# A change to a kernel

A Trainium2 kernel in Tile for eight cores. Each change is traced through the code before it is run; then its result is given, and at the end why.

## The inputs

From the reference program:

~~~python
D_MODEL = 1024
BATCH = 1
SEQ = 256
DEPTH = 2
GRID_W = 64
CTX_LEN = 256
HEAD_DIM = 64
N_HEADS_A = 8
N_KV_A = 2
N_HEADS_B = 8
N_KV_B = 2
BRANCH_WIDTH = 512
CONV_K = 3
WINDOW = 128
Q_BLOCK = 128
N_BRANCH = 3
N_EXPERTS = 16
EXPERT_HIDDEN = 1024
CAPACITY_FACTOR = 2
ROPE_BASE = 10000.0
EPS = 1e-6
NEG_INF = -1e30
KV_A = N_KV_A * HEAD_DIM
KV_B = N_KV_B * HEAD_DIM
KV_END = 2 * KV_A + 2 * KV_B
OFF_QA = KV_END
OFF_QB = OFF_QA + N_HEADS_A * HEAD_DIM
OFF_CONV = OFF_QB + N_HEADS_B * HEAD_DIM
OFF_GATE = OFF_CONV + 3 * BRANCH_WIDTH
PROJ_WIDTH = OFF_GATE + N_BRANCH * D_MODEL
kernel_name = "hybrid_parallel_gqa_window_shortconv_ecmoe_dit"
_drawn_inputs = setup_float32
def setup_float32(seed: int = 0) -> dict:
    key = jax.random.key(0)
    ks = jax.random.split(key, 22)
    D = D_MODEL
    def nrm(k, shape, scale):
        return jax.random.normal(k, shape, jnp.float32) * scale
    return {
        "x": nrm(ks[0], (BATCH, SEQ, D), 1.0),
        "c": nrm(ks[1], (BATCH, D), 1.0),
        "ctx": nrm(ks[2], (BATCH, CTX_LEN, D), 1.0),
        "c_ctx": nrm(ks[3], (D,), 1.0),
        "w_ada": nrm(ks[4], (DEPTH, D, 6 * D), 0.5 * D ** -0.5),
        "b_ada": nrm(ks[5], (DEPTH, 6 * D), 0.02),
        "g_mix": 1.0 + nrm(ks[6], (DEPTH, D), 0.02),
        "g_ffn": 1.0 + nrm(ks[7], (DEPTH, D), 0.02),
        "w_in": nrm(ks[8], (DEPTH, D, PROJ_WIDTH), D ** -0.5),
        "qg_a": 1.0 + nrm(ks[9], (DEPTH, HEAD_DIM), 0.02),
        "kg_a": 1.0 + nrm(ks[10], (DEPTH, HEAD_DIM), 0.02),
        "qg_b": 1.0 + nrm(ks[11], (DEPTH, HEAD_DIM), 0.02),
        "kg_b": 1.0 + nrm(ks[12], (DEPTH, HEAD_DIM), 0.02),
        "sink_b": nrm(ks[13], (DEPTH, N_HEADS_B), 0.5),
        "conv_w": nrm(ks[14], (DEPTH, CONV_K, BRANCH_WIDTH), CONV_K ** -0.5),
        "w_branch": nrm(ks[15], (DEPTH, N_BRANCH, BRANCH_WIDTH, D), BRANCH_WIDTH ** -0.5),
        "w_out": nrm(ks[16], (DEPTH, D, D), D ** -0.5),
        "w_router": nrm(ks[17], (DEPTH, D, N_EXPERTS), D ** -0.5),
        "w_e_gate": nrm(ks[18], (DEPTH, N_EXPERTS, D, EXPERT_HIDDEN), D ** -0.5),
        "w_e_up": nrm(ks[19], (DEPTH, N_EXPERTS, D, EXPERT_HIDDEN), D ** -0.5),
        "w_e_down": nrm(ks[20], (DEPTH, N_EXPERTS, EXPERT_HIDDEN, D), EXPERT_HIDDEN ** -0.5),
    }
def setup_float32(seed=0):
    import zlib
    import numpy as np
    out = dict(_drawn_inputs(seed))
    spreads = {}
    factors = {'ctx': 2.706,
     'g_mix': 4.532,
     'g_ffn': 6.314,
     'qg_a': 22.165,
     'kg_a': 23.655,
     'qg_b': 27.698,
     'kg_b': 31.77,
     'sink_b': 8.0}
    for name, (base, spread) in spreads.items():
        noise = np.random.default_rng([zlib.crc32(name.encode()), seed]).standard_normal(out[name].shape)
        drawn = base * np.exp(spread * noise) if base else spread * noise
        out[name] = __import__('jax').numpy.asarray(drawn.astype(out[name].dtype))
    for name, factor in factors.items():
        out[name] = (out[name] * factor).astype(out[name].dtype)
    return out
def setup_inputs():
    return {k: jnp.asarray(v).astype(jnp.bfloat16) for k, v in setup_float32(0).items()}
~~~

## The kernel

This version passes the check below. Parts that the changes do not touch are left out, as marked.

~~~python
import ml_dtypes
import numpy as np
import concourse.bass as bass
from concourse import mybir
BF = mybir.dt.bfloat16
F16 = mybir.dt.float16
F32 = mybir.dt.float32
ALU = mybir.AluOpType
ACT = mybir.ActivationFunctionType
AX = mybir.AxisListType
EIGHT = ("core_a", "core_b", "hbm")
EPS = 1e-6
NEG = -1e30
LNEXP = "natural_log_exp_and_others"
NSLOT = 12
NSEM = 31
INFLIGHT = 4.0
R0 = 28.0
R1 = 22.0
RELEASE = ((2.3, 2.3, 1.5, 2.3), (2.3, 1.5, 0.7, 2.3))
def CONV_ENG(nc):
    return nc.vector
def input_shard_spec():
    return {
        "x": (None, None, EIGHT),
        "ctx": (None, None, EIGHT),
        "c": (None, EIGHT),
        "c_ctx": (EIGHT,),
        "w_ada": (None, EIGHT, None),
        "g_mix": (None, EIGHT),
        "g_ffn": (None, EIGHT),
        "conv_w": (None, None, EIGHT),
        "w_router": (None, EIGHT, None),
        "w_e_gate": (None, EIGHT, None, None),
        "w_e_up": (None, EIGHT, None, None),
        "w_e_down": (None, EIGHT, None, None),
    }
def _tables():
    t = {}
    eye = np.eye(128, dtype=np.float32)
    blk = np.zeros((128, 128), np.float32)
    blk[:64, :64] = 4.0
    blk[64:, 64:] = 4.0
    rot = np.zeros((128, 128), np.float32)
    for h in range(2):
        for i in range(32):
            rot[h * 64 + 32 + i, h * 64 + i] = -1.0
            rot[h * 64 + i, h * 64 + 32 + i] = 1.0
    inv = 10000.0 ** (-np.arange(16, dtype=np.float32) / 16)
    tok = np.arange(256)
    ang = np.concatenate([(tok // 64)[:, None] * inv, (tok % 64)[:, None] * inv], -1).astype(np.float32)
    fi = np.arange(128) % 32
    cos, sin = np.cos(ang).T[fi], np.sin(ang).T[fi]
    jr = np.tile((np.arange(128) % 32 + 1)[None], (128, 1))
    t["t16"] = np.concatenate([eye, blk, rot, cos, sin, jr, np.tile(np.eye(64), (2, 2))], 1).astype(np.float16)
    q = np.arange(256)[:, None]
    k = np.arange(256)[None]
    m = np.where(np.abs(q - k) <= 128, 0.0, NEG).astype(np.float32).reshape(2, 128, 256)
    m = m.transpose(1, 0, 2).reshape(128, 512)
    t["maskb"] = np.stack([np.zeros_like(m), m]).astype(ml_dtypes.bfloat16)
    t["idb"] = eye.astype(ml_dtypes.bfloat16)
    e0 = np.zeros((32, 8, 128), np.float32)
    e1 = np.zeros((32, 8, 128), np.float32)
    for c in range(8):
        for e in range(2):
            for j in range(32):
                for st in range(2):
                    e0[st * 16 + 2 * c + e, c, st * 64 + e * 32 + j] = 1.0
                    e1[2 * c + e, c, st * 64 + e * 32 + j] = 1.0
    t["sel"] = np.concatenate([e0, e1[:, :, 0:128]], 1).astype(np.float16)
    pc = np.zeros((8, 128, 387), np.float32)
    pc[4:, :, 0] = 1.0
    pc[:4, :, 1] = NEG
    pc[:, :, 2] = np.arange(128) % 32 + 1
    pc[:, :32, 3:131] = e0.transpose(1, 0, 2)
    pc[:, :32, 131:259] = e1.transpose(1, 0, 2)
    pc[:, :, 259:387] = eye
    t["pc"] = pc
    return t
def kernel(tc, ins, outs):
    nc = tc.nc
    V, S, G, PE, SY = nc.vector, nc.scalar, nc.gpsimd, nc.tensor, nc.sync
    T = {k: nc.inline_tensor(v, name="tab_" + k) for k, v in _tables().items()}
    pid = nc.sync.partition_id()
    pida = nc.scalar.partition_id()
    ET = mybir.EngineType
    with (
        tc.sbuf_pool(name="per", bufs=1) as per,
        tc.sbuf_pool(name="wx", bufs=NSLOT) as wxp,
        tc.sbuf_pool(name="ww", bufs=1) as wwp,
        tc.sbuf_pool(name="wk", bufs=1) as wk,
        tc.psum_pool(name="ps", bufs=1) as pp,
        tc.manual_schedule(engines={ET.Activation, ET.SP, ET.PE}),
    ):
        def bank(shape, dt=F32):
            return pp.tile(shape, dt, name="bk", tag="bk", bufs=6)
        def lbank(shape, dt=F32):
            return pp.tile(shape, dt, name="lo", tag="lo", bufs=2)
        def P(shape, dt, name):
            return per.tile(shape, dt, name=name)
        paced = []
        DEP = mybir.DependencyInfo(mybir.DependencyClass.Sync, mybir.DependencyReason.DATA)
        hold = []
        bulk = []
        def release(us, after=None):
            if after is not None:
                hold.append(after)
            while bulk and us > 0:
                cost, fn = bulk.pop(0)
                fn()
                us -= cost
        def later(out, in_, cost):
            bulk.append((cost, lambda: wdma(out, in_, cost)))
        def wdma(out, in_, cost=0.79):
            i = SY.dma_start(out=out, in_=in_)
            left = INFLIGHT
            for prev, c in reversed(paced):
                left -= c
                if left < 0:
                    tc.add_manual_dep(i.ins, prev.ins.name, DEP, reason="pace")
                    break
            paced.append((i, cost))
            while hold:
                tc.add_manual_dep(i.ins, hold.pop().ins.name, DEP, reason="hold")
            return i
        cT = P([128, 2], BF, "cT")
        S.dma_start(out=cT[:, 0:1], in_=ins["c"].rearrange("a d -> d a"))
        SY.dma_start(out=cT[:, 1:2], in_=ins["c_ctx"][:].unsqueeze(1))
        identb = P([128, 128], BF, "identb")
        S.dma_start(out=identb[:], in_=T["idb"][:, :])
        identb = identb[:]
        S.preload_act_table_set("exp_and_others")
        wa = []
        for l in range(2):
            wa.append([wxp.tile([128, 4096], BF, name="wa", tag="wx"), wxp.tile([128, 4096], BF, name="wa", tag="wx")])
        def wac(l, m):
            return wa[l][m // 32][:, (m % 32) * 128:(m % 32 + 1) * 128]
        xin = wk.tile([128, 4, 128], BF, name="xin", tag="mg")
        SY.dma_start(out=xin[:, 0:2, :], in_=ins["x"][0].rearrange("(i p) d -> p i d", p=128))
# ... lines 140 to 147 left out
        def alloc_mixer(l):
            w = {}
            w["q"] = wwp.tile([128, 8, 128], BF, name="wq")
            w["k"] = wwp.tile([128, 8, 64], BF, name="wkk")
            w["v"] = wwp.tile([128, 8, 64], BF, name="wv")
            w["cv"] = wwp.tile([128, 3, 8, 64], BF, name="wcv")
            w["g"] = wwp.tile([128, 3, 8, 128], BF, name="wg")
            w["b"] = wwp.tile([128, 2, 4, 128], BF, name="wb")
            w["c"] = wwp.tile([128, 8, 128], BF, name="wc")
            w["o"] = wwp.tile([128, 8, 128], BF, name="wo")
            return w
        def mixer_qkv(l, w, f):
            wl = w_in[l].rearrange("(k p) f -> p k f", p=128)
            kc = (pid // 4) * 256 + ((pid // 2) % 2) * 64
            f(w["q"][:], wl[:, :, bass.ds(512 + pid * 128, 128)], 1.46)
            f(w["k"][:], wl[:, :, bass.ds(kc, 64)], 0.73)
            f(w["v"][:], wl[:, :, bass.ds(kc + 128, 64)], 0.73)
        def mixer_rest(l, w):
            wl = w_in[l].rearrange("(k p) f -> p k f", p=128)
            for j in (1, 2, 0):
                later(w["cv"][:, j], wl[:, :, bass.ds(1536 + 512 * j + pid * 64, 64)], 0.73)
            for j in (2, 0, 1):
                later(w["g"][:, j], wl[:, :, bass.ds(3072 + 1024 * j + pid * 128, 128)], 1.46)
            wb = ins["w_branch"][l]
            for hf in range(2):
                later(w["c"][hf * 64:(hf + 1) * 64], wb[2].rearrange("(R p) f -> p R f", p=64)[:, :, bass.ds(pid * 128, 128)], 0.73)
            for j in range(2):
                later(w["b"][:, j], wb[j].rearrange("(R p) f -> p R f", p=128)[:, :, bass.ds(pid * 128, 128)], 0.73)
            later(w["o"][:], ins["w_out"][l].rearrange("(R p) f -> p R f", p=128)[:, :, bass.ds(pid * 128, 128)], 1.46)
# ... lines 177 to 188 left out
        def gain_loads():
            for qi, (na, nb) in enumerate((("qg_a", "qg_b"), ("kg_a", "kg_b"))):
                for bi, nm in enumerate((na, nb)):
                    G.dma_start(out=gains[:, bi, qi, :], in_=ins[nm].rearrange("l d -> d l"))
        def small_loads():
            SY.dma_start(out=pc[:], in_=T["pc"][bass.ds(pid, 1)].squeeze(0))
            SY.dma_start(out=t16[:], in_=T["t16"][:, :])
        pidg = nc.gpsimd.partition_id()
        def late_loads():
            G.dma_start(out=mask[:], in_=T["maskb"][bass.ds(pidg // 4, 1)].squeeze(0).rearrange("p (a b) -> p a b", a=2))
            G.dma_start(out=sinkr[:], in_=ins["sink_b"].rearrange("l (g h) -> g l h", h=2)[bass.ds(pidg % 4, 1)].broadcast_to([128, 2, 2]))
            for hf in range(2):
                G.dma_start(out=cvw[hf * 64:(hf + 1) * 64], in_=ins["conv_w"].rearrange("l j d -> d l j"))
            G.dma_start(out=gml[:, :, 1], in_=ins["g_ffn"].rearrange("l d -> d l"))
            G.dma_start(out=wr[:], in_=ins["w_router"].rearrange("l d e -> d l e"))
            G.dma_start(out=selt[:], in_=T["sel"][:, :, :])
        gain_loads()
        def load_ada():
            for l, i, c0 in ((0, 0, 2048), (0, 1, 4096), (1, 0, 0), (1, 0, 2048), (1, 1, 4096)):
                for h in range(2):
                    o = c0 % 4096 + h * 1024
                    later(wa[l][i][:, o:o + 1024], ins["w_ada"][l][:, c0 + h * 1024:c0 + (h + 1) * 1024], 0.78)
# ... lines 211 to 220 left out
        shr = P([128, 8, 2, 3], F32, "shr")
        ss8 = P([8, 512], F32, "ss8")
        xbuf = P([128, 8, 512], F16, "xbuf")
        obuf = P([128, 8, 512], F16, "obuf")
        cbuf = P([128, 8, 256], F16, "cbuf")
        mbuf = P([128, 8, 512], F16, "mbuf")
        lbuf = cbuf[:].rearrange("p R f -> p (R f)").bitcast(F32)
        ybuf = obuf[:].rearrange("p R f -> p (R f)")[:, 0:1024].rearrange("p (R f) -> p R f", R=8)
        def r8(t, n):
            return t[:, 0:8 * n].rearrange("p (R f) -> p R f", R=8)
        lall = [r8(lbuf, 100), r8(lbuf, 50)]
        x2all = [xbuf[:], r8(xbuf[:].rearrange("p R f -> p (R f)"), 256)]
        fall = mbuf[:, 0:4].rearrange("p R f -> p (R f)").bitcast(BF).rearrange("p (i R d) -> p i R d", i=2, R=8)
        shared = [mA, mB, shr, ss8, xbuf, obuf, cbuf, mbuf]
        with tc.collective(replica_groups=[list(range(8))], shared_outs=[b[:] for b in shared], sems=NSEM) as cc:
            sems = iter(cc.sems)
            def xchg(dst, src, **kw):
                s = next(sems)
                cc.remote_dma_broadcast_einops(dst, src, remote_sem=s, **kw)
                cc.wait_inc(s, 16, acquire=[dst])
            tc2 = P([128, 2], F32, "tc2")
            S.activation(tc2[:], cT[:], ACT.Tanh, scale=0.5)
            S.preload_act_table_set(LNEXP)
            xres = P([128, 512], F32, "xres")
            bx = bank([128, 512], BF)
            for tt in range(4):
                PE.transpose(bx[:, tt * 128:(tt + 1) * 128], xin[:, tt, :], identb)
            for p in range(2):
                V.tensor_copy(xres[:, p * 256:(p + 1) * 256], bx[:, p * 256:(p + 1) * 256])
            def send_ss(a, b_):
                n = b_ - a
                sq = wk.tile([128, 256], BF, name="sq", tag="sq1", bufs=2)
                S.activation(sq[:, 0:n], xres[:, a:b_], ACT.Square)
                send_ss2(a, b_, sq)
            def send_ss2(a, b_, sq):
                n = b_ - a
                bs = bank([128, 512])
                PE.matmul(bs[0:1, 0:n], onesb[:], sq[:, 0:n], start=True, stop=True)
                ssp = wk.tile([1, 256], F32, name="ssp", tag="ssp")
                i = S.copy(ssp[:, 0:n], bs[0:1, 0:n])
                xchg(ss8[:, a:b_], ssp[:, 0:n], repeat="R p f -> S (R p) f")
                return i
            def send_x(l, a, b_):
                xg = wk.tile([128, 256], F16, name="xg", tag="xg", bufs=2)
                xi = V.tensor_scalar(out=xg[:, 0:b_ - a], in0=xres[:, a:b_], scalar1=g1[:, l, a // 256:a // 256 + 1], scalar2=None, op0=ALU.mult)
                xchg(xbuf[:, :, a:b_], xg[:, 0:b_ - a], repeat="R p f -> S p R f")
                return xi
            send_ss(0, 256)
            send_ss(256, 512)
            si = P([128, 2], F32, "si")
            V.scalar_tensor_tensor(out=si[:], in0=tc2[:], scalar=1.0, in1=cT[:], op0=ALU.add, op1=ALU.mult)
            V.tensor_scalar(out=si[:], in0=si[:], scalar1=0.5, scalar2=None, op0=ALU.mult)
            s4 = P([128, 4], F16, "s4")
            V.tensor_copy(s4[:, 0:2], si[:])
            V.tensor_tensor(out=s4[:, 2:4], in0=si[:], in1=s4[:, 0:2], op=ALU.subtract)
            b = bank([128, 16, 4])
            for m in range(16):
                PE.matmul(b[:, m, :], wac(0, m), s4[:], start=True, stop=True)
            pA = P([128, 16, 4], F32, "pA")
            pAi = V.tensor_copy(pA[:], b[:])
            xchg(mA[:], pA[:].rearrange("p (v s) c -> p v s c", s=8), rearrange="R p v S c -> S p R v c")
            mod = P([128, 12, 2], F32, "mod")
            def fold(dst, src, nv, v0):
                t = wk.tile([128, 10, 2], F32, name="foldt", tag="foldt")
                V.tensor_reduce(out=t[:, 0:nv, :], in_=src[:].rearrange("p R v (h c) -> p v c R h", h=2), axis=AX.XY, op=ALU.add)
                V.tensor_tensor(out=dst, in0=t[:, 0:nv, :], in1=bad[:, v0:v0 + nv].unsqueeze(2).broadcast_to([128, nv, 2]), op=ALU.add)
            hold.append(pAi)
            W = alloc_mixer(0)
            small_loads()
            mixer_qkv(0, W, wdma)
            def mk_rstd(rstd, a, b_):
                br = bank([128, 512])
                PE.matmul(br[:, 0:b_ - a], ones8[:], ss8[:, a:b_], start=True, stop=True)
                S.activation(rstd[:, a:b_], br[:, 0:b_ - a], ACT.Ln, bias=eps[:])
                S.activation(rstd[:, a:b_], rstd[:, a:b_], ACT.Exp, scale=-0.5)
            rstd0 = wk.tile([128, 512], F32, name="rstd0", tag="rstd")
            mk_rstd(rstd0, 0, 256)
            mk_rstd(rstd0, 256, 512)
            xr = wk.tile([128, 512], F32, name="xr", tag="f32a", bufs=2)
            for st in range(2):
                sl = slice(st * 256, (st + 1) * 256)
                V.tensor_tensor(out=xr[:, sl], in0=xres[:, sl], in1=rstd0[:, sl], op=ALU.mult)
            gsel = P([128, 2, 2], F32, "gsel")
            sinkv = P([128, 2, 2], F32, "sinkv")
            nsink = P([128, 2, 2], F32, "nsink")
            cosg = P([128, 2, 2, 256], F16, "cosg")
            rotg = P([128, 2, 2, 128], F16, "rotg")
            cvf = P([128, 2, 3], F32, "cvf")
            own16 = P([32, 2, 128], F16, "own16")
            gd = P([128, 2, 2], F32, "gd")
            def consts0():
                bg = bank([128, 2, 2, 2])
                PE.matmul(bg[:].rearrange("p a b c -> p (a b c)"), t16[0:64, 1024:1152], gains[:].rearrange("p a b c -> p (a b c)"), start=True, stop=True)
                ga = P([128, 2, 2], F32, "ga")
                V.tensor_copy(ga[:], bg[:, 0])
                V.tensor_tensor(out=gd[:], in0=bg[:, 1], in1=ga[:], op=ALU.subtract)
                V.scalar_tensor_tensor(out=gsel[:], in0=gd[:], scalar=core[:, 0:1], in1=ga[:], op0=ALU.mult, op1=ALU.add)
            def consts(l):
                for qi in range(2):
                    V.tensor_scalar(out=rotg[:, qi, l], in0=rot_f, scalar1=gsel[:, qi, l:l + 1], scalar2=None, op0=ALU.mult)
                    V.tensor_scalar(out=cosg[:, qi, l], in0=cos_t, scalar1=gsel[:, qi, l:l + 1], scalar2=None, op0=ALU.mult)
            def consts2():
                V.tensor_scalar(out=sinkv[:], in0=sinkr[:], scalar1=core[:, 0:1], scalar2=core[:, 1:2], op0=ALU.mult, op1=ALU.add)
                V.tensor_scalar(out=nsink[:], in0=sinkv[:], scalar1=-1.0, scalar2=None, op0=ALU.mult)
                V.tensor_copy(cvf[:], cvw[:])
                V.tensor_copy(own16[:], pc[0:32, 3:259].rearrange("p (l f) -> p l f", l=2))
            fold(mod[:, 0:2, :], mA, 2, 0)
            g1 = P([128, 2, 2], F32, "g1")
            g2 = P([128, 2, 2], F32, "g2")
            def mkgain(dst, l, gi):
                V.scalar_tensor_tensor(out=dst[:, l, :], in0=mod[:, l * 6 + (1 if gi == 0 else 4), :], scalar=1.0,
                                       in1=gml[:, l, gi:gi + 1].broadcast_to([128, 2]), op0=ALU.add, op1=ALU.mult)
            mkgain(g1, 0, 0)
            for st in range(2):
                sl = slice(st * 256, (st + 1) * 256)
                xg = wk.tile([128, 256], F16, name="xg", tag="xg", bufs=2)
                xgi = V.tensor_scalar(out=xg[:], in0=xr[:, sl], scalar1=g1[:, 0, st:st + 1], scalar2=mod[:, 0, st:st + 1], op0=ALU.mult, op1=ALU.add)
                xchg(xbuf[:, :, sl], xg[:], repeat="R p f -> S p R f")
            with tc.issue_after(xgi.ins):
                consts0()
                consts(0)
                late_loads()
                consts2()
                consts(1)
            mixer_rest(0, W)
            load_ada()
            gt1h = P([128, 2, 2], F32, "gt1h")
            def ada_units():
                pB = wk.tile([128, 80, 4], F32, name="pB", tag="f32a", bufs=2)
                for h0, (l, m0, n) in enumerate(((0, 16, 32), (1, 0, 48))):
                    b = lbank([128, 48, 4])
                    for m in range(n):
                        PE.matmul(b[:, m, :], wac(l, m0 + m), s4[:], start=True, stop=True)
                        if m % 8 == 7:
                            if m == n - 1:
                                V.tensor_copy(pB[:, h0 * 32:h0 * 32 + n, :], b[:, 0:n, :])
                                if h0 == 1:
                                    xchg(mB[:], pB[:].rearrange("p (v s) c -> p v s c", s=8), rearrange="R p v S c -> S p R v c")
                            yield
            def ada_fold():
                fold(mod[:, 2:12, :], mB, 10, 2)
                for l in range(2):
                    V.tensor_scalar(out=gt1h[:, l, :], in0=mod[:, l * 6 + 2, :], scalar1=0.5, scalar2=None, op0=ALU.mult)
                mkgain(g2, 0, 1)
            def ada_gather():
                mkgain(g1, 1, 0)
                mkgain(g2, 1, 1)
                shp = P([128, 2, 3], F32, "shp")
                for i, v in enumerate((3, 6, 9)):
                    V.tensor_copy(shp[:, :, i], mod[:, v, :])
                xchg(shr[:], shp[:], repeat="R p c i -> S p R c i")
            def warm(n, after=None):
                b = lbank([128, 512])
                for _ in range(n):
                    i = PE.matmul(b[:], ident16, t16[:, 0:512], start=True, stop=True)
                    if after is not None:
                        tc.add_manual_dep(i.ins, after.ins.name, DEP, reason="warm")
                        after = None
            wex = {}
            order = [(nm, e, h) for e in range(2) for nm in ("w_e_gate", "w_e_up") for h in range(2)] + [("w_e_down", e, h) for e in range(2) for h in range(2)]
            def load_experts(l, items):
                for nm, e, h in items:
                    src = ins[nm][l, e].rearrange("(k p) f -> p k f", p=128)
                    def chunk(g, key=(nm, l, e, h), src=src, h=h):
                        if g == 0:
                            wex[key] = wxp.tile([128, 4, 1024], BF, name="wx", tag="wx")
                        wdma(wex[key][:, g, :], src[:, h * 4 + g, :])
                    for g in range(4):
                        bulk.append((0.79, lambda g=g, f=chunk: f(g)))
            load_experts(0, order[:8])
            release(R0, xgi)
            def prologue(w):
                sh16 = wk.tile([128, 8, 2], F16, name="sh16", tag="sh16")
# ... lines 394 to 400 left out
                pb = wk.tile([128, 4], F32, name="pb", tag="pb")
                pbs = wk.tile([128, 4], F32, name="pbs", tag="pbs")
# ... lines 403 to 408 left out
                bv = wk.tile([128, 2, 64], F32, name="bv", tag="bv")
                V.tensor_copy(bv[:], bvp[:])
                return sh16, pb, pbs, bv
            def layer(l, w, pro=None):
                ns = 2 if l == 0 else 1
                nt = 256 * ns
                parts = [(0, 256, 0), (256, 512, 1)] if l == 0 else [(0, 128, 0), (128, 256, 0)]
                xa = xbuf
                deferred = l == 1
                rel = list(RELEASE[l])
                if deferred:
                    sh16, pb, pbs, bv = pro
                    rstd = wk.tile([128, 512], F32, name="rstd", tag="rstd")
                    rtok = wk.tile([128, 4], F32, name="rtok", tag="rtok")
                    rj = wk.tile([128, 128], F32, name="rj", tag="cpay")
                    pbc = wk.tile([128, 4], F32, name="pbc", tag="pbc")
                    pbg = wk.tile([128, 6], F32, name="pbg", tag="pbg")
                    def conv_bias():
                        bb = lbank([128, 16])
                        for j in range(3):
                            for k in range(8):
                                PE.matmul(bb[0:64, j:1 + j], w["cv"][:, j, k, :], sh16[:, k, 0:1], start=(k == 0), stop=(k == 7))
                        V.tensor_copy(pbc[0:64, 0:3], bb[0:64, 0:3])
                    def gate_bias(j):
                        bb = lbank([128, 16])
                        for k in range(8):
                            PE.matmul(bb[:, 0:2], w["g"][:, j, k, :], sh16[:, k, :], start=(k == 0), stop=(k == 7))
                        V.tensor_scalar(out=pbg[:, 2 * j:2 * j + 2], in0=bb[:, 0:2], scalar1=0.5, scalar2=None, op0=ALU.mult)
                    def mk_rtok(tt):
                        V.scalar_tensor_tensor(out=rj[:], in0=rstd[:, tt * 128:(tt + 1) * 128], scalar=1.0, in1=ident32, op0=ALU.mult, op1=ALU.mult, accum_out=rtok[:, tt:tt + 1])
                    mk_rstd(rstd, 0, 256)
                qo = wk.tile([128, 512], F16, name="qq", tag="qq")
                ko = wk.tile([128, 512], F16, name="qk", tag="qk")
                class QK:
                    def __init__(u, qi, st):
                        u.qi, u.st, u.sl = qi, st, slice(st * 256, (st + 1) * 256)
                    def proj(u):
                        u.ps = bank([128, 512])
                        for k in range(8):
                            if u.qi == 0:
                                PE.matmul(u.ps[:, 0:256], w["q"][:, k, :], xa[:, k, u.sl], start=(k == 0), stop=(k == 7))
                            else:
                                for h in range(2):
                                    u.last = PE.matmul(u.ps[h * 64:(h + 1) * 64, 0:256], w["k"][:, k, :], xa[:, k, u.sl], start=(k == 0), stop=(k == 7))
                        sq = wk.tile([128, 256], F16, name="qksq", tag="qksq", bufs=3)
                        if deferred:
                            u.t = wk.tile([128, 256], F32, name="qkt", tag="qkt", bufs=2)
                            V.tensor_tensor(out=u.t[:], in0=u.ps[:, 0:256], in1=rstd[:, u.sl], op=ALU.mult)
                            c = 2 * u.qi + u.st
                            S.activation(sq[:], u.t[:], ACT.Square, scale=1.0 / 16, bias=pbs[:, c:c + 1])
                        else:
                            S.activation(sq[:], u.ps[:, 0:256], ACT.Square, scale=1.0 / 16)
                        u.sq = sq
                    def blk(u):
                        u.p2 = bank([128, 512])
                        PE.matmul(u.p2[:, 0:256], blk, u.sq[:], start=True, stop=True)
                    def norm(u):
                        c = 2 * u.qi + u.st
                        rq = wk.tile([128, 256], F32, name="rq", tag="rq", bufs=2)
                        S.activation(rq[:], u.p2[:, 0:256], ACT.Ln, bias=eps[:])
                        S.activation(rq[:], rq[:], ACT.Exp, scale=-0.5)
                        o = qo if u.qi == 0 else ko
                        qn = wk.tile([128, 256], F16, name="qn", tag="qn", bufs=2)
                        if deferred:
                            V.scalar_tensor_tensor(out=qn[:], in0=u.t[:], scalar=pb[:, c:c + 1], in1=rq[:], op0=ALU.add, op1=ALU.mult)
                        else:
                            V.tensor_tensor(out=qn[:], in0=u.ps[:, 0:256], in1=rq[:], op=ALU.mult)
                        u.o, u.qn = o, qn
                    def fin(u):
                        o, qn = u.o, u.qn
                        if u.st == 0:
                            PE.matmul(u.p2[:, 256:512], rotg[:, u.qi, l, :], qn[:], start=True, stop=True)
                            a = wk.tile([128, 256], F16, name="ra", tag="ra", bufs=2)
                            V.tensor_tensor(out=a[:], in0=qn[:], in1=cosg[:, u.qi, l, :], op=ALU.mult)
                            b2 = wk.tile([128, 256], F16, name="rb", tag="rb", bufs=2)
                            V.tensor_tensor(out=b2[:], in0=u.p2[:, 256:512], in1=sin_t, op=ALU.mult)
                            V.tensor_tensor(out=o[:, u.sl], in0=a[:], in1=b2[:], op=ALU.add)
                        else:
                            V.tensor_scalar(out=o[:, u.sl], in0=qn[:], scalar1=gsel[:, u.qi, l:l + 1], scalar2=None, op0=ALU.mult)
                us = [QK(0, 0), QK(1, 0), QK(1, 1)] + ([QK(0, 1)] if ns == 2 else [])
                pv = bank([128, 4, 64])
                v = wk.tile([128, 4, 64], F16, name="v", tag="v")
                def vproj(tts):
                    for tt in tts:
                        for k in range(8):
                            PE.matmul(pv[:, tt, :], xa[:, k, tt * 128:(tt + 1) * 128], w["v"][:, k, :], start=(k == 0), stop=(k == 7))
                    if deferred:
                        for tt in tts:
                            mk_rtok(tt)
                            V.scalar_tensor_tensor(out=v[:, tt, :], in0=pv[:, tt, :], scalar=rtok[:, tt:tt + 1], in1=bv[:, tt // 2, :], op0=ALU.mult, op1=ALU.add)
                    else:
                        V.tensor_copy(v[:, tts[0]:tts[-1] + 1, :], pv[:, tts[0]:tts[-1] + 1, :])
                np_ = 64 * ns
                cvt = {}
                def conv_proj(j):
# ... lines 504 to 507 left out
                    t = wk.tile([128, 256], F32, name="cvt%d" % j, tag="cvt%d" % j)
                    if deferred:
                        V.tensor_tensor(out=t[0:np_], in0=ps[0:np_, 0:256], in1=rstd[0:np_, 0:256], op=ALU.mult)
                        if j != 2:
                            V.tensor_scalar(out=t[0:np_], in0=t[0:np_], scalar1=pbc[0:np_, j:1 + j], scalar2=None, op0=ALU.add)
                    else:
                        V.tensor_copy(t[0:np_], ps[0:np_, 0:256])
                    cvt[j] = t
# ... lines 516 to 529 left out
                us[2].norm()
                vproj((0, 1))
                if ns == 2:
                    us[3].blk()
                    us[3].norm()
                vproj((2, 3))
                S.preload_act_table_set("exp_and_others")
                if deferred:
                    conv_bias()
                us[2].fin()
                if ns == 2:
                    us[3].fin()
                conv_proj(1)
                u = wk.tile([128, 258], F32, name="u", tag="u")
                pay = wk.tile([128, 256], F16, name="cpay", tag="cpay", bufs=1)
                G.memset(u[:, 0:1], 0.0)
                G.memset(u[:, 257:258], 0.0)
                if ns == 1:
                    G.memset(pay[64:128, :], 0.0)
                cv = wk.tile([128, 256], F32, name="cv", tag="cv", bufs=1)
                def conv_rest():
                    if deferred:
                        V.scalar_tensor_tensor(out=u[0:np_, 1:257], in0=cvt[2][0:np_], scalar=pbc[0:np_, 2:3], in1=cvt[1][0:np_], op0=ALU.add, op1=ALU.mult)
                    else:
                        G.tensor_tensor(out=u[0:np_, 1:257], in0=cvt[2][0:np_], in1=cvt[1][0:np_], op=ALU.mult)
                    G.tensor_scalar(out=cv[0:np_], in0=u[0:np_, 0:256], scalar1=cvf[0:np_, l, 0:1], scalar2=None, op0=ALU.mult)
                    V.scalar_tensor_tensor(out=cv[0:np_], in0=u[0:np_, 1:257], scalar=cvf[0:np_, l, 1:2], in1=cv[0:np_], op0=ALU.mult, op1=ALU.add)
                    V.scalar_tensor_tensor(out=cv[0:np_], in0=u[0:np_, 2:258], scalar=cvf[0:np_, l, 2:3], in1=cv[0:np_], op0=ALU.mult, op1=ALU.add)
                    G.tensor_tensor(out=pay[0:np_], in0=cvt[0][0:np_], in1=cv[0:np_], op=ALU.mult)
                    xchg(cbuf[:], pay[:], repeat="R p f -> S p R f")
                nq = 2 * ns
                at = [dict() for _ in range(nq)]
                osb = wk.tile([128, 512], F16, name="osb", tag="osb")
                def stA(qt):
                    d = at[qt]
                    k0 = 0 if qt < 2 else 2
                    nk = 4 - k0
                    d["k0"], d["nk"] = k0, nk
                    d["mx"] = wk.tile([128, 2], F32, name="mx", tag="mx", bufs=2)
                    d["s"] = []
                    for h in range(2):
                        sp = bank([128, 512])
                        hs = slice(h * 64, (h + 1) * 64)
                        PE.matmul(sp[:, 0:nk * 128], qo[hs, qt * 128:(qt + 1) * 128], ko[hs, k0 * 128:512], start=True, stop=(qt >= 2))
                        if qt < 2:
                            PE.matmul(sp[:, 0:256], identb, mask[:, qt, :], start=False, stop=True)
                        V.tensor_reduce(out=d["mx"][:, h:h + 1], in_=sp[:, 0:nk * 128], axis=AX.X, op=ALU.max)
                        d["s"].append(sp)
                def stB(qt):
                    d = at[qt]
                    nk = d["nk"]
                    ng = wk.tile([128, 2], F32, name="ng", tag="ng", bufs=2)
                    V.scalar_tensor_tensor(out=ng[:], in0=d["mx"][:], scalar=-0.125, in1=nsink[:, l, :], op0=ALU.mult, op1=ALU.min)
                    es = wk.tile([128, 2], F32, name="es", tag="es", bufs=2)
                    V.tensor_tensor(out=es[:], in0=sinkv[:, l, :], in1=ng[:], op=ALU.add)
                    z = wk.tile([128, 2], F32, name="z", tag="z", bufs=2)
                    d["p"] = []
                    for h in range(2):
                        p = wk.tile([128, 512], F16, name="p", tag="p", bufs=3)
                        S.activation(p[:, 0:nk * 128], d["s"][h][:, 0:nk * 128], ACT.Exp, scale=0.125, bias=ng[:, h:h + 1], accum_out=z[:, h:h + 1])
                        d["p"].append(p)
                        if h == 0:
                            S.activation(es[:], es[:], ACT.Exp)
                    d["z"], d["es"] = z, es
                def stC(qt):
                    d = at[qt]
                    nk = d["nk"]
                    pT = bank([128, 2, 4, 128], F16)
                    d["pt"] = wk.tile([128, 2, 4, 128], F16, name="ptS", tag="ptS", bufs=2)
                    for h in range(2):
                        for k in range(nk):
                            PE.transpose(pT[:, h, k, :], d["p"][h][:, k * 128:(k + 1) * 128], ident16)
                    for h in range(2):
                        (S.copy if (h == 0 or qt >= 2) else V.tensor_copy)(d["pt"][:, h, 0:nk, :], pT[:, h, 0:nk, :])
                def stD(qt):
                    d = at[qt]
                    z = d["z"]
                    V.tensor_tensor(out=z[:], in0=z[:], in1=d["es"][:], op=ALU.add)
                    V.reciprocal(z[:], z[:])
                    pob = bank([128, 512])
                    po = pob[:, 0:128].rearrange("p (h d) -> p h d", h=2)
                    oT = pob[:, 128:192].bitcast(F16)
                    for h in range(2):
                        for k in range(d["nk"]):
                            PE.matmul(po[:, h, :], d["pt"][:, h, k, :], v[:, d["k0"] + k, :], start=(k == 0), stop=(k == d["nk"] - 1))
                    ot = wk.tile([128, 2, 64], F16, name="ot", tag="ot", bufs=2)
                    V.tensor_tensor(out=ot[:], in0=po, in1=z[:].unsqueeze(2).broadcast_to([128, 2, 64]), op=ALU.mult)
                    PE.transpose(oT, ot[:].rearrange("p h d -> p (h d)"), ident16)
                    oi = V.tensor_copy(osb[:, qt * 128:(qt + 1) * 128], oT)
                    e = (qt + 1) * 128
                    for a, b_, st in parts:
                        if b_ == e:
                            xchg(obuf[:, :, a:b_], osb[:, a:b_], repeat="R p f -> S p R f")
                            release(rel.pop(0), oi)
                gts = [None] * 3
                gps = {}
                def gate_units(j):
# ... lines 627 to 634 left out
                    if deferred:
                        t = wk.tile([128, 512], F32, name="gtt", tag="f32a", bufs=2)
# ... lines 637 to 639 left out
                def units():
                    for j in (2, 0, 1):
                        yield from gate_units(j)
                    if l == 0:
                        yield from ada_units()
                filler = units()
                def fill(n):
                    for _ in range(n):
                        if next(filler, filler) is filler:
                            break
                def gate_act(j):
                    g = wk.tile([128, 512], F16, name="gt%d" % j, tag="gt%d" % j)
                    if deferred:
                        S.activation(g[:, 0:nt], gps[j][:, 0:nt], ACT.Tanh, scale=0.5, bias=pbg[:, 2 * j:2 * j + 1])
                    else:
                        S.activation(g[:, 0:nt], gps[j][:, 0:nt], ACT.Tanh, scale=0.5)
                    gts[j] = g
# ... lines 657 to 666 left out
                if nq > 2:
# ... lines 668 to 686 left out
                    stD(3)
                else:
                    fill(4)
                    stD(0)
# ... lines 691 to 698 left out
                mg = wk.tile([128, 512], F16, name="mg", tag="mg")
                t2 = wk.tile([128, 512], F32, name="brt2", tag="f32a", bufs=2)
# ... lines 701 to 708 left out
                for a, b_, st in parts:
# ... lines 710 to 716 left out
                    t0 = wk.tile([128, 256], F32, name="brt0", tag="brt0")
                    V.scalar_tensor_tensor(out=t0[:, 0:n], in0=gts[0][:, a:b_], scalar=1.0, in1=pss[0][:, 0:n], op0=ALU.add, op1=ALU.mult)
                    V.tensor_tensor(out=t2[:, a:b_], in0=t0[:, 0:n], in1=t2[:, a:b_], op=ALU.add)
                    t1 = wk.tile([128, 256], F32, name="brt1", tag="brt1")
# ... lines 721 to 724 left out
                if l == 0:
                    ada_fold()
                warm(2)
                ntt = 2 * ns
                npay = ntt * 17 + ns * 16
                bl = bank([128, 128])
                xg = wk.tile([128, 512], F16, name="xg2", tag="qk")
                sq = wk.tile([128, 512], BF, name="sq2", tag="cvt0")
                bT = bank([128, 4, 128], F16)
                x2p = wk.tile([128, 512], F16, name="x2p", tag="qq")
                lp = wk.tile([128, 100], F32, name="lp", tag="lp")
                sh2b = wk.tile([128, 2], F16, name="sh2b", tag="sh2b", bufs=1)
                V.tensor_copy(sh2b[:], mod[:, l * 6 + 3, :])
                for st in range(ns):
                    o0 = ntt * 17 + st * 16
# ... lines 740 to 758 left out
                if l == 0:
# ... lines 760 to 769 left out
                    ada_gather()
                else:
                    release(1e9)
                lg = wk.tile([128, 100], F32, name="lg", tag="lg")
                V.tensor_reduce(out=lg[:, 0:npay], in_=lall[l].rearrange("p R f -> p f R"), axis=AX.X, op=ALU.add)
                rst = wk.tile([128, 4], F32, name="rst", tag="rst")
                S.activation(rst[:, 0:ntt], lg[:, ntt * 16:ntt * 17], ACT.Ln, scale=1.0 / 1024, bias=eps[:])
                S.activation(rst[:, 0:ntt], rst[:, 0:ntt], ACT.Exp, scale=-0.5)
                af = wk.tile([128, 2, ns, 16], F32, name="af", tag="af")
# ... lines 779 to 783 left out
                am = wk.tile([128, 2, ns], F32, name="am", tag="am")
# ... lines 785 to 795 left out
                aT = wk.tile([128, 256], F32, name="aT", tag="u")
                V.tensor_copy(aT[0:nr], ba[0:nr])
                wrk = wk.tile([128, 256], F32, name="wrk", tag="cvt1")
                m8 = wk.tile([32, 8], F32, name="m8", tag="m8")
                cur = aT
                for r in range(4):
# ... lines 802 to 804 left out
                    if r == 1:
                        warm(7, mri)
                msk = wk.tile([128, 256], F32, name="msk", tag="cvt2")
                V.tensor_scalar(out=msk[0:nr], in0=wrk[0:nr], scalar1=0.0, scalar2=None, op0=ALU.is_lt)
                pos = wk.tile([128, 256], F32, name="pos", tag="cv")
                V.tensor_tensor_scan(out=pos[0:nr], data0=msk[0:nr], data1=zer[0:nr].broadcast_to([nr, 256]), initial=0.0, op0=ALU.add, op1=ALU.add)
                pm = wk.tile([32, 256], F16, name="pm", tag="pm")
# ... lines 812 to 816 left out
                sg = wk.tile([128, 2, 128], F16, name="sg", tag="sg")
                so = wk.tile([128, 2, 128], F16, name="so", tag="so")
                V.tensor_tensor(out=so[:], in0=bo[:], in1=jrow.unsqueeze(1).broadcast_to([128, 2, 128]), op=ALU.is_equal)
                V.tensor_tensor(out=sg[:, :, 0:rows].rearrange("p i (s j) -> p i s j", s=ns), in0=so[:, :, 0:rows].rearrange("p i (s j) -> p i s j", s=ns),
                                in1=rst[:, 0:ntt].rearrange("p (s i) -> p i s", s=ns).unsqueeze(3).broadcast_to([128, 2, ns, 64]), op=ALU.mult)
                warm(2)
                xs = wk.tile([128, 8, 128], F16, name="xs", tag="rstd")
                for hb in range(2):
                    bg = bank([128, 4, rows])
                    for bi in range(4):
                        for st in range(ns):
                            for i in range(2):
                                tt = st * 2 + i
                                PE.matmul(bg[:, bi, st * 64:(st + 1) * 64], x2all[l][:, hb * 4 + bi, tt * 128:(tt + 1) * 128], sg[:, i, st * 64:(st + 1) * 64],
                                          start=(i == 0), stop=(i == 1))
                    s2 = shr[:, hb * 4:(hb + 1) * 4, 0:ns, 0 if l == 0 else 2].unsqueeze(3).broadcast_to([128, 4, ns, 64])
                    V.tensor_tensor(out=xs[:, hb * 4:(hb + 1) * 4, 0:rows].rearrange("p b (s j) -> p b s j", s=ns),
                                    in0=bg[:].rearrange("p b (s j) -> p b s j", s=ns), in1=s2, op=ALU.add)
                nj = 32 * ns
                aus = []
                for e in range(2):
# ... lines 838 to 845 left out
                    th = wk.tile([128, 8, nj], F16, name="th", tag="ptS", bufs=2)
                    S.activation(th[:], hp[0][:], ACT.Tanh, scale=0.5)
                    h1 = wk.tile([128, 8, nj], F32, name="h1", tag="f32a", bufs=2)
                    V.scalar_tensor_tensor(out=h1[:], in0=th[:], scalar=1.0, in1=hp[0][:], op0=ALU.add, op1=ALU.mult)
                    au = wk.tile([128, 8, nj], BF, name="au", tag="gt%d" % e)
# ... lines 851 to 856 left out
                oh = wk.tile([128, 256], F16, name="oh", tag="ra", bufs=2)
                V.tensor_scalar(out=oh[:], in0=bow[:], scalar1=jcol, scalar2=None, op0=ALU.is_equal)
                gj = wk.tile([128, 256], F32, name="gj", tag="cv")
                gate = wk.tile([128, 1], F32, name="gate", tag="gate")
                V.scalar_tensor_tensor(out=gj[:], in0=oh[:], scalar=0.5, in1=bga[:], op0=ALU.mult, op1=ALU.mult, accum_out=gate[:])
                sgt = []
                def scatter(c2):
                    bs = lbank([128, 2, 256])
                    for c in range(2):
                        PE.matmul(bs[:, c, :], sel[l][:, c2 * 2 + c, :], pm[0:nr], start=True, stop=True)
                    sgc = wk.tile([128, 2, 256], F16, name="sgt", tag=("brt0", "brt1", "mg", "osb")[c2])
                    V.tensor_scalar(out=sgc[:], in0=bs[:], scalar1=jcol, scalar2=None, op0=ALU.is_equal)
                    sgt.append(sgc)
                scatter(0)
                scatter(1)
                y = wk.tile([128, 1024], F16, name="y", tag="f32a", bufs=2)
                for hf in range(2):
                    ps = bank([128, 512])
                    cs = slice(hf * 512, (hf + 1) * 512)
                    for f in range(8 // (3 - ns)):
                        for e in range(2):
                            for st in range(2):
                                r0 = st * 64 + e * 32
                                if ns == 2:
                                    ff, lo, last = f, st * 32, f == 7
                                else:
                                    ff, lo, last = st * 4 + f, 0, f == 3
                                PE.matmul(ps[r0:r0 + 32, :], aus[e][:, ff, lo:lo + 32], wex["w_e_down", l, e, ff // 4][:, ff % 4, cs],
                                          start=(f == 0), stop=last, tile_position=(0, r0))
                    scatter(2 + hf)
                    yi = S.activation(y[:, cs], ps[:], ACT.Copy, scale=gate[:])
                S.preload_act_table_set(LNEXP)
                xchg(ybuf[:], y[:], rearrange="R p (S f) -> S p R f")
                if l == 0:
                    release(2.1, yi)
                    npro = prologue(nw)
                warm(2)
                pcs = []
                for a, b_, st in parts:
                    n = b_ - a
                    a0 = a - st * 256
                    ps = bank([128, 512])
                    hs = slice(st * 64, (st + 1) * 64) if ns == 2 else slice(0, 128)
                    for c in range(8):
                        PE.matmul(ps[:, 0:n], ybuf[hs, c, :], sgt[c // 2][hs, c % 2, a0:a0 + n], start=(c == 0), stop=(c == 7))
                    pcs.append(ps)
                for ci, (a, b_, st) in enumerate(parts):
                    V.scalar_tensor_tensor(out=xres[:, a:b_], in0=pcs[ci][:, 0:b_ - a], scalar=mod[:, l * 6 + 5, st:st + 1], in1=xres[:, a:b_], op0=ALU.mult, op1=ALU.add)
                    if l == 0:
                        sq = wk.tile([128, 256], BF, name="sq", tag="sq1", bufs=2)
                        S.activation(sq[:], xres[:, a:b_], ACT.Square)
                        send_x(1, a, b_)
                        si_ = send_ss2(a, b_, sq)
                        if ci == 1:
                            load_experts(1, order)
                            release(R1, si_)
                    else:
                        bf_ = bank([128, 128])
                        PE.transpose(bf_[:], xres[:, a:b_], ident32)
                        fp = wk.tile([128, 128], BF, name="fp", tag="fp", bufs=2)
                        V.tensor_copy(fp[:], bf_[:])
                        xchg(fall[:, ci], fp[:], repeat="R p d -> S p R d")
                if l == 0:
                    warm(6)
                    return nw, npro
            warm(8, xgi)
            nw, npro = layer(0, W)
            layer(1, nw, pro=npro)
        for i in range(2):
            SY.dma_start(out=outs[0][0, i * 128:(i + 1) * 128, :], in_=fall[:, i].rearrange("p R d -> p (R d)"))
~~~

## The check

Each version is built for the chip and then run in the instruction-level simulator with its race detector on. The run must end, and the outputs must be finite and agree with the reference within bounds. A version can fail by a data race, a semaphore race, a deadlock, NaN or inf, wrong values, a read of memory that it has not written, or a refusal by the build. The simulator fills memory that was never written with NaN and refuses most reads of bytes that still belong to an earlier tile. Tile gives a tile its slot at its first write; tiles of one tag take their slots in the order in which the code first writes them, while other ready work may be reordered; a deadlock over slots is found when the kernel is built.

## Change 1, to the kernel above

~~~diff
--- before.py
+++ after.py
@@ -15,9 +15,9 @@
 NSLOT = 12
 NSEM = 31
 INFLIGHT = 4.0
-R0 = 28.0
+R0 = 22.0
 R1 = 22.0
-RELEASE = ((2.3, 2.3, 1.5, 2.3), (2.3, 1.5, 0.7, 2.3))
+RELEASE = ((2.3, 0, 0, 2.3), (1.5, 0, 0, 1.5))
 def CONV_ENG(nc):
     return nc.vector
 def input_shard_spec():
@@ -90,7 +90,7 @@
         tc.sbuf_pool(name="ww", bufs=1) as wwp,
         tc.sbuf_pool(name="wk", bufs=1) as wk,
         tc.psum_pool(name="ps", bufs=1) as pp,
-        tc.manual_schedule(engines={ET.Activation, ET.SP, ET.PE}),
+        tc.manual_schedule(engines={ET.Activation, ET.SP, ET.PE, ET.DVE}),
     ):
         def bank(shape, dt=F32):
             return pp.tile(shape, dt, name="bk", tag="bk", bufs=6)
@@ -256,7 +256,7 @@
                 n = b_ - a
                 bs = bank([128, 512])
                 PE.matmul(bs[0:1, 0:n], onesb[:], sq[:, 0:n], start=True, stop=True)
-                ssp = wk.tile([1, 256], F32, name="ssp", tag="ssp")
+                ssp = wk.tile([1, 258], F32, name="ssp", tag="ssp" if a == 0 else "u")
                 i = S.copy(ssp[:, 0:n], bs[0:1, 0:n])
                 xchg(ss8[:, a:b_], ssp[:, 0:n], repeat="R p f -> S (R p) f")
                 return i
@@ -328,9 +328,9 @@
             g1 = P([128, 2, 2], F32, "g1")
             g2 = P([128, 2, 2], F32, "g2")
             def mkgain(dst, l, gi):
-                V.scalar_tensor_tensor(out=dst[:, l, :], in0=mod[:, l * 6 + (1 if gi == 0 else 4), :], scalar=1.0,
+                return V.scalar_tensor_tensor(out=dst[:, l, :], in0=mod[:, l * 6 + (1 if gi == 0 else 4), :], scalar=1.0,
                                        in1=gml[:, l, gi:gi + 1].broadcast_to([128, 2]), op0=ALU.add, op1=ALU.mult)
-            mkgain(g1, 0, 0)
+            g1i = mkgain(g1, 0, 0)
             for st in range(2):
                 sl = slice(st * 256, (st + 1) * 256)
                 xg = wk.tile([128, 256], F16, name="xg", tag="xg", bufs=2)
@@ -565,7 +565,7 @@
                     k0 = 0 if qt < 2 else 2
                     nk = 4 - k0
                     d["k0"], d["nk"] = k0, nk
-                    d["mx"] = wk.tile([128, 2], F32, name="mx", tag="mx", bufs=2)
+                    d["mx"] = wk.tile([128, 2], F32, name="mx", tag="mx", bufs=4)
                     d["s"] = []
                     for h in range(2):
                         sp = bank([128, 512])
@@ -578,11 +578,11 @@
                 def stB(qt):
                     d = at[qt]
                     nk = d["nk"]
-                    ng = wk.tile([128, 2], F32, name="ng", tag="ng", bufs=2)
+                    ng = wk.tile([128, 2], F32, name="ng", tag="ng", bufs=4)
                     V.scalar_tensor_tensor(out=ng[:], in0=d["mx"][:], scalar=-0.125, in1=nsink[:, l, :], op0=ALU.mult, op1=ALU.min)
-                    es = wk.tile([128, 2], F32, name="es", tag="es", bufs=2)
+                    es = wk.tile([128, 2], F32, name="es", tag="es", bufs=4)
                     V.tensor_tensor(out=es[:], in0=sinkv[:, l, :], in1=ng[:], op=ALU.add)
-                    z = wk.tile([128, 2], F32, name="z", tag="z", bufs=2)
+                    z = wk.tile([128, 2], F32, name="z", tag="z", bufs=4)
                     d["p"] = []
                     for h in range(2):
                         p = wk.tile([128, 512], F16, name="p", tag="p", bufs=3)
@@ -917,9 +917,9 @@
                         V.tensor_copy(fp[:], bf_[:])
                         xchg(fall[:, ci], fp[:], repeat="R p d -> S p R d")
                 if l == 0:
-                    warm(6)
+                    warm(3)
                     return nw, npro
-            warm(8, xgi)
+            warm(6, g1i)
             nw, npro = layer(0, W)
             layer(1, nw, pro=npro)
         for i in range(2):
~~~

### Trace

1. Hunks in order.
 - `R0` 28→22 and the `RELEASE` tuples: how many queued weight DMAs are emitted at each `release` call (SP queue, `wx` slots, `ww` tiles, the `hold` list).
 - `ET.DVE` joins `manual_schedule`: Vector instructions keep code order.
 - `ssp`: shape [1,258]; tag `ssp` for a == 0, otherwise tag `u`.
 - `mkgain` returns its instruction; `g1i` is named.
 - `mx`, `ng`, `es`, `z`: `bufs` 2→4.
 - `warm(6)`→`warm(3)` at the end of layer 0; `warm(8, xgi)`→`warm(6, g1i)`.

2. `R0`. Could a mixer or modulation weight now be read before its DMA is emitted? Bulk order: `mixer_rest(0)` costs cv 3×0.73 = 2.19, g 3×1.46 = 4.38, c 1.46, b 1.46, o 1.46, sum 10.95. `load_ada` adds 10×0.78 = 7.8, reaching 18.75. With 22 left to spend, 3.25 remains, and `while bulk and us > 0` emits expert chunks at 3.25, 2.46, 1.67, 0.88 and 0.09: five chunks. Every cv, g, c, b, o and `wa` DMA therefore precedes `layer(0, W)` in code. The old 28 left 9.25, giving 12 chunks. The five new ones cover one whole half tensor and the first chunk of the next.

3. Remaining layer-0 experts. `order[:8]` is 32 chunks, so 27 remain. The printed pops in `stD` occur at e = 256 and e = 512: 2.3 emits three chunks (2.3, 1.51, 0.72), and 0 emits none. Before the change, 12 + 3 + 3 were emitted there, and even all four old values (3+3+2+3) reach only 23 of 32. The old version thus also needed a later flush in unprinted lines before `wex` is read; a missing chunk 0 would be a KeyError at build. The block beginning `if l == 0:` whose sibling is `release(1e9)` is left out (lines 760 to 769), so the size of that flush is not visible. No failure follows from a printed line, but this stays a residual risk.

4. `release(0, oi)`. Does a zero budget lose a dependency or pop an empty list? `hold.append(after)` runs first, the loop body does not, and the held instruction stays until the next `wdma`, where `while hold` drains it. That DMA then waits on Vector copies which precede it in code. Both tuples keep four entries, so `rel.pop(0)` behaves as before.

5. Layer 1. `load_experts(1, order)` queues 48 chunks, then `release(R1, si_)` with R1 unchanged. After 1.5 and 0, `release(1e9)` in the `else` branch empties the queue before the expert matmuls. The expert reads of layer 1 are closed by that line. The next-layer mixer queue sits partly in unprinted lines.

6. Vector in code order. A chain of data dependencies alone cannot close a cycle, since each producer is earlier in code. A cycle needs a tile whose first write waits for a slot whose previous owner is still needed later in code. tags that Vector first-writes are among the places to test.

7. `mx`, `ng`, `es`, `z`. In layer 0 `nq` = 4. `mx` is written in `stA` and read in `stB`; `es` and `z` live until `stD`. With two slots, stA(2) ahead of stB(0) on an ordered Vector queue would block for ever. With four, qt = 0..3 take slots 0..3 and no layer-0 write waits. Layer 1 has qt = 0, 1, and the layer-0 owners ended with `stD(3)`. The interleaving is partly unprinted, but four slots make it irrelevant for these four tags.

8. `p` with 3 buffers. Writers are Activation, readers PE, both ordered already. The Vector input of the exps, `ng`, comes from `stB` itself, ahead of them in code. `ptS` (2) is written by `S.copy` or `V.tensor_copy` in `stC` and freed by the matmuls of `stD`. Could stC(2) precede stD(0)? Its h = 0 copy is on Activation, ordered before too, and PE order was already fixed; such a sequence would have stalled `S.copy` while later `stD` needs only `z` and `es`. The exact sequence in lines 668 to 686 is not printed.

9. `f32a`, two slots. Layer 0: xr, pB, t2, h1, h1, y. `xr` ends at `xgi`; pB ends at its `xchg` inside the filler, before `ada_fold`; t2 takes the slot of xr, h1(0) that of pB, h1(1) that of t2 after its last merge use, y that of h1(0) after `au`. All prior uses are earlier in code. Layer 1 adds three `gtt` tiles: the third needs the first freed by `gate_act` on Activation. If the third were written on Vector before an `ng` that Activation needs ahead of that `gate_act`, a deadlock would result. Lines 637 to 639 and 691 to 698 are left out, so the position cannot be tested.

10. PSUM. `bank` has six slots. Printed at us[3].blk: ps3, p2 of us[2], pv and the new p2 are live, with ps2 freed by `us[2].norm()`. Attention needs two score banks per qt, one `pT` and one `pob`; two score pairs plus these make six. Vector reads follow in code. For `lbank` in `scatter`, each bs is freed by the `is_equal` directly after it.

11. `ssp` in tag `u` (one slot, [128,258] F32, 1032 bytes; the new tile has the same row). First writes: ssp(256), u, aT, ssp(256) at the end of layer 0, u, aT. Could `G.memset(u[:, 0:1], 0.0)` overwrite ssp while its broadcast is still reading? Gpsimd is not in the manual set, but Tile holds the first write for the release of the earlier owner, which includes the `xchg` source read. The layer-0 end copy waits for aT. Only `ssp[:, 0:n]`, n = 256, is read, and `S.copy` writes exactly that. The a == 0 tile keeps its own slot, so the two sends overlap safely.

12. `g1i`. `mkgain` is called before `warm`, and the instruction is used as `after.ins.name`, like `xgi` was. It is earlier than `xgi` on Vector, so the PE dependency points backward in code. `ident16` and `t16` still arrive by `small_loads`, a tracked read. Shorter warms write only scratch in `lbank`, which nothing reads; `start=True, stop=True` makes each matmul independent.

13. Vector blocking on `consts2` for `sinkr` and `cvw`: those loads are Gpsimd DMAs with no Vector predecessor of a later position. The pB copies wait on PE, which waits on `wa` DMAs emitted under `R0`, held at most by `xgi`. No backward edge appears.

14. Space and semaphores: eight tiny extra tiles at 32 bytes are about 256 bytes per partition, plus the small ssp growth; the total cannot be formed. The number of `xchg` calls is unchanged, so 31 semaphores serve as before.

15. Weighing. No certain fault was found. The remaining dangers are a deadlock over `gtt` or `ptS` in unprinted ordering, then a weight not yet emitted. The riskiest new access is ssp in slot `u`, closed by the release-before-first-write order of one tag. The forecast is a pass.

Verdict before the run: it passes the check (chance of passing: 77 in 100).

### Result

The version passed the check.

## Why change 1 passed

A near version deadlocked:

~~~text
concourse.bass_interp.DeadlockException: Deadlock detected!
Tile z_627 (needed by I-629, InstActivation from kernel.py::589) is waiting for a slot of tag 'z' (without tag= or offset=, a tile's tag is its name) of pool 'wk' (bufs=2); all of that tag's slots are held by z_518, z_537.
Tile es_625 (needed by I-626, InstTensorTensor from kernel.py::584) is waiting for a slot of tag 'es' (without tag= or offset=, a tile's tag is its name) of pool 'wk' (bufs=2); all of that tag's slots are held by es_516, es_535.
If the tiles on a line above must be live at the same time, raise bufs= for their tag or give some of them another tag.
[cut]
~~~

From that version to this one (the hunks that bear on the fault; 5 others are left out):

~~~diff
--- before.py
+++ after.py
@@ -579,9 +579,9 @@
                     d = at[qt]
                     nk = d["nk"]
-                    ng = wk.tile([128, 2], F32, name="ng", tag="ng", bufs=2)
+                    ng = wk.tile([128, 2], F32, name="ng", tag="ng", bufs=4)
                     V.scalar_tensor_tensor(out=ng[:], in0=d["mx"][:], scalar=-0.125, in1=nsink[:, l, :], op0=ALU.mult, op1=ALU.min)
-                    es = wk.tile([128, 2], F32, name="es", tag="es", bufs=2)
+                    es = wk.tile([128, 2], F32, name="es", tag="es", bufs=4)
                     V.tensor_tensor(out=es[:], in0=sinkv[:, l, :], in1=ng[:], op=ALU.add)
-                    z = wk.tile([128, 2], F32, name="z", tag="z", bufs=2)
+                    z = wk.tile([128, 2], F32, name="z", tag="z", bufs=4)
                     d["p"] = []
                     for h in range(2):
~~~

The easiest place to break is Vector in code order, added by `ET.DVE`. In `stB`, `es` is first written by Vector and `z` by Activation's `accum_out`; both are last read in `stD`, whose opening Vector instruction is `V.tensor_tensor(out=z[:], in0=z[:], in1=d["es"][:], op=ALU.add)`. If the `stB` of a third query tile comes before the first tile's `stD`, two slots leave the new `es` waiting for a reader that stands later on the same ordered engine.

No hunk shown changes `ET.DVE`, so the near version is taken to have it too, but with `bufs=2`. Its message shows the third `es` (`es_625`) waiting with both slots held by `es_516` and `es_535`, and `z_627` behind `z_518` and `z_537`. That these are tiles 2, 0 and 1 of layer 0 is likely, since the calls are in left-out lines.

Here `es` and `z` have `bufs=4`. `nq = 2 * ns` is 4 in layer 0, so all four tiles own a slot and no first write waits. Layer 1 needs two.

The passing kernel also had `bufs=2`. It left Vector out of the manual set, so ready Vector work could move forward and free a slot. That a tile gets its slot at first write comes from the check's text. That the engines named in `tc.manual_schedule` keep code order is stated by neither the check nor the printed message; it is inferred from that call and agrees with these runs. A build-time deadlock yields no program, so nothing reached a chip.

The trace in hindsight. The forecast was right. Step 7 decided it: four slots for qt = 0..3, with `es` and `z` live until `stD`. Its worked example, `mx` with `stA(2)` ahead of `stB(0)`, is not what the message prints; that names `es` and `z`.

Step 8 is false where "later `stD` needs only `z` and `es`": `stD` also reads `d["pt"]` and `v`. Step 13 is false at "held at most by `xgi`": `wdma` also adds `reason="pace"` dependencies. Step 10 is false where it counts the `p2` of `us[2]` as live at `us[3].blk()`: `us[2]` is `QK(1, 1)`, whose `fin` does not touch `u.p2`, so the last read of that bank is the `ACT.Ln` in `us[2].norm()`, just as the last read of its `ps` is in that call.

Steps 3, 8, 9 and 10 leaned on left-out lines. The pass settles their doubts for this build: the remaining expert chunks are emitted, and neither `gtt` nor `ptS` deadlocks.

To carry over. When an engine is put into code order, compare each tag's slot count with how many of its tiles are first written before the first one's last reader, if that reader sits later on an ordered engine.
